# A change to a kernel

A Trainium2 kernel in Tile. Each change is traced through the code before it is run; then its result is given, and at the end why.

## The inputs

From the reference program:

~~~python
D_MODEL = 1024
BATCH = 1
SEQ = 256
DEPTH = 2
EPS = 1e-6
HG_HEADS = 4
HG_HEAD_DIM = 128
HG_DIM = HG_HEADS * HG_HEAD_DIM
GLA_HEADS = 4
GLA_DK = 64
GLA_DV = 128
GLA_KDIM = GLA_HEADS * GLA_DK
GLA_VDIM = GLA_HEADS * GLA_DV
GLA_RANK = 16
GLA_TAU = 16.0
LA_CHUNK = 64
NSA_HEADS = 8
NSA_KV_GROUPS = 2
NSA_REP = NSA_HEADS // NSA_KV_GROUPS
NSA_DH = 64
NSA_DIM = NSA_HEADS * NSA_DH
NSA_KV_DIM = NSA_KV_GROUPS * NSA_DH
CMP_STRIDE = 16
CMP_BLK = 2 * CMP_STRIDE
CMP_HID = 128
SLC_BLK = 64
N_SEL = 16
WIN = 512
Q_BLOCK = 128
ROPE_THETA = 500000.0
ROT_DIM = NSA_DH // 4
N_BRANCH = 3
FF_DIM = ((8 * D_MODEL // 3 + 255) // 256) * 256
IN_SPLITS = (HG_DIM, HG_DIM, HG_DIM, HG_DIM,
             GLA_KDIM, GLA_KDIM, GLA_VDIM, GLA_RANK, GLA_VDIM,
             NSA_DIM, NSA_KV_DIM, NSA_KV_DIM, NSA_KV_DIM, NSA_KV_DIM, NSA_KV_DIM, NSA_KV_DIM,
             3 * NSA_HEADS,
             N_BRANCH * D_MODEL)
IN_COLS = sum(IN_SPLITS)
CHUNK = 64
N_ODD = DEPTH // 2
def setup_inputs(seed=0):
    out = dict(first_inputs(seed))
    for name, value in second_inputs(seed + 1).items():
        if name != "x":
            out[name + "_2"] = value
    return out
def setup_inputs(seed=0):
    import zlib
    import numpy as np
    out = dict(_drawn_inputs(seed))
    spreads = {}
    factors = {'hg_lb': 2.908,
     'hg_norm_g': 4.204,
     'gla_norm_g': 3.474,
     'cmp_pos_k': 22.271,
     'pool_scale_2': 3.583,
     'rel_bias_2': 4.864,
     'ssm_conv_b_2': 5.849,
     'ssm_D_2': 3.702,
     'ssm_norm_w_2': 3.419,
     'moe_b_group_2': 17.644,
     'moe_b_expert_2': 22.626,
     'cmp_pos_v': 2.886,
     'norm2_g': 3.132}
    for name, (base, spread) in spreads.items():
        noise = np.random.default_rng([zlib.crc32(name.encode()), seed]).standard_normal(out[name].shape)
        drawn = base * np.exp(spread * noise) if base else spread * noise
        out[name] = __import__('jax').numpy.asarray(drawn.astype(out[name].dtype))
    for name, factor in factors.items():
        out[name] = (out[name] * factor).astype(out[name].dtype)
    return out
~~~

## The kernel

This version passes the check below. Parts that the changes do not touch are left out, as marked.

~~~python
from contextlib import ExitStack
import numpy as np
import concourse.bass as bass
import concourse.tile as tile
from concourse import mybir
from concourse._compat import with_exitstack
F32 = mybir.dt.float32
F32R = mybir.dt.float32r
BF16 = mybir.dt.bfloat16
U8 = mybir.dt.uint8
RATE, ARATE = 1.0, 0.7
AHK = 2
LATE = (("hf0", "hf1", "small"), ("hf0", "hf1"), ("q0",), (("dt",), ("b", 0)))
# ... lines 14 to 16 left out
OP = mybir.AluOpType
AX = mybir.AxisListType
PSUM = bass.MemoryType.PSUM
D = 1024
T = 256
KC = 8
FF = 2816
NEG = -1.0e30
# ... lines 25 to 33 stand in the diff
    o, d = 0, {}
    for n, w in items:
        d[n] = (o, w)
        o += w
    return d, o
_COFF, _CW = _offsets(_CONST)
_CR = _COFF["masks"][0]
def _constants():
    c = np.zeros((128, _CW), np.float32)
    def put(n, a):
        o, w = _COFF[n]
# ... lines 45 to 51 stand in the diff
    u, t = i[:, None], i[None, :]
    expo, masks = [], []
    for h in (64, 32, 16, 8, 4, 2, 1):
        mid = (t // (2 * h)) * 2 * h + h
# ... lines 56 to 62 left out
    put("expo", np.stack(expo, 1).astype(np.float32))
    put("masks", np.stack(masks, 1).astype(np.float32))
# ... lines 65 to 71 left out
    put("rope", rot.T)
    inv = np.float32(500000.0) ** (-np.arange(0, 16, 2, dtype=np.float32) / np.float32(16))
    ang = np.arange(256, dtype=np.float32)[None, :] * inv.astype(np.float32)[:, None]
    cos = np.ones((128, 256), np.float32)
# ... lines 76 to 80 left out
    put("cos", cos)
    put("sin", sin)
    put("causal", np.where(i[None, :] <= i[:, None], 0.0, NEG))
    put("chunk", np.where(i[None, :] // 64 <= (127 - i[:, None]) // 64, 0.0, NEG))
    n = np.arange(15)
    tt = np.arange(2)[None, :, None] * 128 + i[:, None, None]
    put("cmp_mask", np.where(n[None, None, :] * 16 + 31 <= tt, 0.0, NEG).astype(np.float32))
    put("cmp_ok", (tt[:, :, 0] >= 31).astype(np.float32))
    pool = np.zeros((128, 4, 384), np.float32)
    for g, w in enumerate((2, 4, 8, 16)):
        full = np.zeros((256, 256), np.float32)
        for tq in range(256):
            lo = max(0, tq - w + 1)
            full[lo:tq + 1, tq] = np.float32(1.0) / np.float32(min(tq + 1, w))
            full[tq, tq] -= 1.0
        pool[:, g, 0:256] = full[0:128]
        pool[:, g, 256:384] = full[128:256, 128:256]
    put("pool", pool)
# ... lines 99 to 104 stand in the diff
_VEC = [
    ("norm1_g", 16), ("norm2_g", 16), ("hg_lb", 8), ("hg_norm_g", 8), ("gla_norm_g", 8), ("final_norm_g", 8),
    ("c_2", 8), ("ada_b_2", 96), ("norm1_w_2", 16), ("norm2_w_2", 16), ("pool_scale_2", 4),
    ("ssm_conv_w_2", 128), ("ssm_conv_b_2", 32), ("ssm_norm_w_2", 16), ("final_norm_w_2", 8), ("ssm_D_2", 16),
# ... lines 109 to 113 left out
def _pack(inputs):
    v = np.zeros((128, _VW), np.float32)
    def put(n, a):
        o, w = _VOFF[n]
        v[:, o:o + w] = a
    for n, _ in _VEC:
        if n == "ssm_D_2":
            a = np.repeat(np.asarray(inputs[n]).reshape(-1), 64)
        elif n in ("pos_k", "pos_v"):
            a = np.asarray(inputs["cmp_" + n])
            put(n, a.reshape(2, 16, 128).transpose(2, 0, 1).reshape(128, 32))
            continue
        elif n == "moe_shift_b":
            a = np.asarray(inputs["ada_b_2"]).reshape(2, 6, 128, 8)[:, 3]
            put(n, a.transpose(1, 0, 2).reshape(128, 16))
# ... lines 129 to 131 left out
        put(n, a.reshape(-1, 128).T)
    mb = np.concatenate([np.asarray(inputs["moe_b_group_2"]).reshape(2, 4),
                         np.asarray(inputs["moe_b_expert_2"]).reshape(2, 32)], 1)
    row = np.concatenate([np.asarray(inputs["ssm_dt_bias_2"]).reshape(-1),
                          np.asarray(inputs["ssm_A_log_2"]).reshape(-1), mb.reshape(-1)])[None]
# ... lines 137 to 142 left out
def kernel_body(ctx: ExitStack, tc: tile.TileContext, A, out, parts=None, taps=None):
# ... lines 144 to 146 left out
    const = ctx.enter_context(tc.tile_pool(name="const", bufs=1))
    res = ctx.enter_context(tc.tile_pool(name="res", bufs=1))
    wr = ctx.enter_context(tc.tile_pool(name="wr", bufs=5))
    ws = ctx.enter_context(tc.tile_pool(name="ws", bufs=4))
    t4 = ctx.enter_context(tc.tile_pool(name="t4", bufs=20))
    t2 = ctx.enter_context(tc.tile_pool(name="t2", bufs=8))
    t1 = ctx.enter_context(tc.tile_pool(name="t1", bufs=10))
# ... lines 154 to 158 left out
    def T4(dt=F32, name="t4"):
        return t4.tile([128, 1024], dt, tag="t4", name=name)
    def T2(dt=F32, name="t2"):
        return t2.tile([128, 512], dt, tag="t2", name=name)
    def T1(dt=F32, name="t1"):
        return t1.tile([128, 256], dt, tag="t1", name=name)
    def PM():
        return pm.tile([128, 512], F32, tag="pm", name="pm")
    def PA():
        return pa.tile([128, 512], F32, tag="pa", name="pa")
    V, S, G, P = nc.vector, nc.scalar, nc.gpsimd, nc.tensor
    lut, turns = {"set": None}, {}
    SETS = {AF.Exp: (6, 0), AF.Ln: (6,), AF.Tanh: (0, 18), AF.Silu: (18,)}
# ... lines 172 to 184 left out
    def act(o, i, func, **kw):
        sets = SETS.get(func)
        if sets is None:
            return S.activation(o, i, func, **kw)
        if lut["set"] not in sets:
            use_tables(sets[0])
        t = turn_of()
        ins = S.activation(o, i, func, **kw)
        if t[0]:
            behind(ins.ins, [t[0]])
        t[1].append(ins.ins)
        return ins
    cst = const.tile([128, _CR], F32, name="cst")
    vec = const.tile([128, _VW], F32, name="vec")
    row = const.tile([128, _RW], F32, name="row")
    def C(n):
        o, w = _COFF[n]
        return cst[:, o:o + w]
    def C2(n, w):
        o, _ = _COFF[n]
        return cst[:, o:o + w]
    def VC(n, j=0, w=None):
        o, ww = _VOFF[n]
        return vec[:, o + j:o + (ww if w is None else j + w)]
# ... lines 209 to 215 stand in the diff
    for c in range(2):
        nc.sync.dma_start(xt[c], xin[:, c, :])
    use_tables(6)
    nc.scalar.dma_start(vec, A["vec"])
    nc.gpsimd.dma_start(row, A["row"].to_broadcast([128, _RW]))
    plan = []
    at = {"load": 0, "split": 0, "take": 0}
    live, raws = {}, {}
    def split(src, hi, lo):
        act(hi, src, AF.Copy)
        V.tensor_tensor(lo, src, hi.bitcast(F32), op=OP.subtract)
# ... lines 227 to 236 left out
    def emit_split(i):
        key, kc, n, _ = plan[i]
# ... lines 239 to 243 left out
        for k0 in range(0, kc, step):
            m = min(step, kc - k0)
            hi, lo = (ws.tile([128, 1024], F32R, tag=nm, name=nm)[:, 0:m * n].rearrange("p (k n) -> p k n", k=m) for nm in ("whi", "wlo"))
            split(r[:, k0:k0 + m, :], hi, lo)
            pieces.append((k0, m, hi, lo))
# ... lines 249 to 430 left out
    def mm3(ps, lh, rh, n, start=True, stop=True):
        total = 3 * n
        i = 0
        for a, b in ((0, 0), (0, 1), (1, 0)):
            for k in range(n):
                P.matmul(ps, lh(k)[a], rh(k)[b], start=(start and i == 0), stop=(stop and i == total - 1),
                         skip_group_check=True)
# ... lines 438 to 441 left out
        for q, (k0, m, hi, lo) in enumerate(w):
# ... lines 443 to 453 left out
    def prod_early(jobs, w, x, cost=0.0):
        first = True
        for p in range(2):
            for k0, m, *parts in w:
                for k in range(m):
                    for o, f in jobs:
                        lhsT, rhs = f(parts[p][:, k, :], x(k0 + k)[0])
                        P.matmul(o, lhsT, rhs, start=first, stop=False, skip_group_check=True)
                        first = False
        for q, (k0, m, hi, lo) in enumerate(w):
            for o, f in jobs:
                for k in range(m):
                    lhsT, rhs = f(hi[:, k, :], x(k0 + k)[1])
                    P.matmul(o, lhsT, rhs, start=False, stop=(q == len(w) - 1 and k == m - 1), skip_group_check=True)
            if cost:
                tick(cost * m)
    def cm_jobs(ps, n=2):
        return [(ps[:, i * 256:i * 256 + 256], lambda w, x, i=i: (w[:, i * 128:i * 128 + 128], x)) for i in range(n)]
    def cm2(w, h, early=False):
        ps = PM()
        (prod_early if early else prod)(cm_jobs(ps), w, h, cost=0.33)
        return ps
    def cm_small(w, h, n):
        ps = PM()
# ... lines 478 to 480 left out
        ps = PM()
        prod([(ps[:, t * 256:t * 256 + 256], lambda w, x, t=t: (x[:, t * 128:t * 128 + 128], w)) for t in range(2)], w, h, cost=0.33)
        return ps
    def rstd_tok(ps, n, scale):
        r, v, t = (t1.tile([128, 8], F32, tag="rtok", name=nm, bufs=8)[:, 0:n] for nm in ("rtok", "rv", "rt"))
        act(r, ps, AF.Ln, bias=eps[:, 0:1], scale=scale)
        act(r, r, AF.Exp, scale=-0.5)
        V.tensor_scalar(v, ps, scale, EPS, op0=OP.mult, op1=OP.add)
        newton(r, v, t)
        return r
    def newton(r, v, t):
        V.tensor_tensor(t, v, r, op=OP.mult)
        V.scalar_tensor_tensor(t, t, -0.5, r, op0=OP.mult, op1=OP.mult)
        V.scalar_tensor_tensor(r, t, 1.5, r, op0=OP.add, op1=OP.mult)
    def spread(r, n):
        ps = PA()
# ... lines 497 to 505 stand in the diff
            self.ps, self.g, self.sq = None, g, []
            use_tables(6)
        def add(self, j):
            sq = T2(name="sq")
            act(sq, flat(x[:, 2 * j:2 * j + 2, :]), AF.Square)
            self.sq += [(0, 2 * j + i, sq[:, i * 256:i * 256 + 256]) for i in range(2)]
            if self.g is not None:
                sq = T2(name="sq")
                for i in range(2):
                    act(sq[:, i * 256:i * 256 + 256], x[:, 2 * j + i, :], AF.Square, scale=self.g[:, 2 * j + i:2 * j + i + 1])
                    self.sq.append((256, 2 * j + i, sq[:, i * 256:i * 256 + 256]))
        def sums(self):
            if self.ps is None:
                self.ps = PA()
            for c, k, sq in self.sq:
                q = k % 4 * 32
                P.matmul(self.ps[q:q + 32, c:c + 256], ones[:, 0:32], sq, start=(k < 4 and c == 0), stop=(k >= 4), skip_group_check=True)
            self.sq = []
        def finish(self):
            self.sums()
            n = 256 if self.g is None else 512
            s = T2(name="nsum")[:, 0:n]
            act(s, self.ps[:, 0:n], AF.Copy)
            self.ps = PA()
            for i in range(n // 128):
                P.matmul(self.ps[:, i:i + 1], s[:, i * 128:i * 128 + 128], C("quads"))
        def tok(self):
            self.finish()
            return rstd_tok(self.ps[:, 0:2], 2, 1.0 / D)
        def all(self):
            return spread(self.tok(), 2)
        def twice(self):
            self.finish()
            r, v, t = (t1.tile([128, 8], F32, tag="rtok", name=nm, bufs=8)[:, 0:4] for nm in ("rtok", "rv", "rt"))
            V.tensor_scalar(v[:, 0:2], self.ps[:, 0:2], 1.0 / D, EPS, op0=OP.mult, op1=OP.add)
            V.tensor_scalar(t[:, 0:2], v[:, 0:2], EPS, None, op0=OP.mult)
            V.scalar_tensor_tensor(v[:, 2:4], self.ps[:, 2:4], 1.0 / D, t[:, 0:2], op0=OP.mult, op1=OP.add)
            act(r, v, AF.Ln)
# ... lines 544 to 546 left out
    class Gained:
        def __init__(self, g):
            self.g, self.hs = g, [[v3(T4(F32R, name="h_hl")) for _ in range(2)] for _ in range(2)]
        def add(self, j):
            for k in (2 * j, 2 * j + 1):
                hi, lo = self(k)
# ... lines 553 to 556 left out
    def norm_h(r, gcol, shift=None, mid=None):
        hs = [[v3(T4(F32R, name="h_hl")) for _ in range(2)] for _ in range(2)]
        hf = [T1(name="h") for _ in range(KC)]
        for k, h in enumerate(hf):
            hi = hs[k // 4][0][:, k % 4, :]
# ... lines 562 to 568 left out
        for k, h in enumerate(hf):
            hi, lo = hs[k // 4][0][:, k % 4, :], hs[k // 4][1][:, k % 4, :]
# ... lines 571 to 575 left out
    def gates_silu(dst_ap, ps_ap, n):
        th = T2(name="th")[:, 0:n]
        act(th, ps_ap, AF.Tanh, scale=0.5)
        V.scalar_tensor_tensor(dst_ap, th, 1.0, ps_ap, op0=OP.add, op1=OP.mult)
    def flat(ap):
        return ap.rearrange("p a t -> p (a t)")
    def v3(tl, n=4):
        return tl.rearrange("p (a t) -> p a t", a=n)
# ... lines 584 to 588 left out
    eps = const.tile([128, 1], F32, name="eps")
    V.memset(eps, EPS)
    ssq = t1.tile([128, 8], F32, tag="rtok", name="ssq", bufs=8)[:, 0:2]
    for c in range(2):
        act(T4(name="xsq"), xt[c], AF.Square, accum_out=ssq[:, c:c + 1])
    r_in = rstd_tok(ssq, 2, 1.0 / D)
    h_in = Gained(VC("norm1_g", 0, 8)) if "a0" in parts else None
    for k in range(0, KC, 2):
        ps = PA()
        for kk in range(2):
            for c in range(2):
                P.transpose(ps[:, kk * 256 + c * 128:kk * 256 + c * 128 + 128], xt[c][:, (k + kk) * 128:(k + kk) * 128 + 128], ident)
        if k < 4:
            V.tensor_copy(flat(x[:, k:k + 2, :]), ps)
        else:
            act(flat(x[:, k:k + 2, :]), ps, AF.Copy)
# ... lines 605 to 608 left out
    tmpc = [T4(name="tmpc") for _ in range(3)]
    mo, eo = _COFF["masks"][0], _COFF["expo"][0]
    nc.gpsimd.dma_start(tmpc[0][:, 0:704], A["consts"][:, mo:mo + 704])
    nc.gpsimd.dma_start(tmpc[1], A["consts"][:, eo:eo + 1024])
    nc.gpsimd.dma_start(tmpc[2][:, 0:128], A["consts"][:, eo + 1024:eo + 1152])
    masks_u = const.tile([128, 448], U8, name="masks_u")
    G.tensor_copy(masks_u, tmpc[0][:, 0:448])
# ... lines 616 to 621 stand in the diff
    ident_b = const.tile([128, 128], BF16, name="ident_b")
    G.tensor_copy(ident_b, ident)
    count_b = const.tile([128, 2, 128], BF16, name="count_b")
    G.tensor_copy(count_b[:, 0, :], C("tris"))
    G.memset(count_b[:, 1, :], 1.0)
    causal_b = const.tile([128, 128], BF16, name="causal_b")
    G.tensor_copy(causal_b, tmpc[0][:, 448:576])
    chunk_b = const.tile([128, 128], BF16, name="chunk_b")
    G.tensor_copy(chunk_b, tmpc[0][:, 576:704])
    cact = const.tile([128, 8], F32, name="cact")
    mods = {l: res.tile([128, 48], F32, name=f"mod{l}") for l in range(2) if f"b{l}" in parts}
    moe_shift = {l: res.tile([128, 8], F32, name=f"mshift{l}") for l in mods}
    def ada_start():
        cc = VC("c_2")
        act(cact, cc, AF.Tanh, scale=0.5)
        V.scalar_tensor_tensor(cact, cact, 1.0, cc, op0=OP.add, op1=OP.mult)
        V.tensor_scalar(cact, cact, 0.5, None, op0=OP.mult)
    accs = []
    def ada_v(l, g, r):
        acc = T1(name="aacc")
        V.tensor_scalar(acc, r[:, 0, :], cact[:, 0:1], None, op0=OP.mult)
        for k in range(1, KC):
            V.scalar_tensor_tensor(acc, r[:, k, :], cact[:, k:k + 1], acc, op0=OP.mult, op1=OP.add)
            if k % 2:
                yield 0.7
        accs.append((l, g, acc))
        if g % 4 == 3 or g == 23:
            some = list(accs)
            accs.clear()
            ps = PA()
            for q, (_, _, acc) in enumerate(some):
                P.matmul(ps[q * 32:q * 32 + 32, 0:256], ones[:, 0:32], acc, start=True, stop=True, skip_group_check=True)
            n = len(some)
            sm = T1(name="asum")
            act(sm[0:n * 32, :], ps[0:n * 32, 0:256], AF.Copy)
# ... lines 657 to 665 stand in the diff
                V.tensor_tensor(cut.rearrange("p (q k) -> p q k", k=8), sm.rearrange("p (q k) -> p q k", k=8), C("fold").unsqueeze(2).to_broadcast([128, 32, 8]), op=OP.mult)
                V.tensor_reduce(m, cut.rearrange("p (q k) -> p k q", k=8), axis=AX.X, op=OP.add)
                V.tensor_tensor(m, m, VC("moe_shift_b", l * 8, 8), op=OP.add)
            yield 0.3
    def shifted(out, keys, shift, name, vector=False):
        for key in keys:
            r = raws[key]
            w = r.shape[2]
            m = min(w, 128)
            if vector:
                acc = T1(name="sacc")[:, 0:w]
# ... lines 677 to 680 left out
            for i in range(w // m):
                if vector:
                    P.matmul(ps[0:m, i:i + 1], acc[:, i * m:i * m + m], ones[:, 0:1])
                for k in range(0 if vector else KC):
                    P.matmul(ps[0:m, i:i + 1], r[:, k, i * m:i * m + m], shift[:, k:k + 1], start=(k == 0), stop=(k == KC - 1), skip_group_check=True)
            out[key] = res.tile([128, 2], F32, name=f"{name}{len(out)}")
            V.tensor_copy(out[key][0:m, 0:w // m], ps[0:m, 0:w // m])
    def late(ps, r, bias):
        t, o = T2(name="late"), T2(name="lateb")
        V.tensor_tensor(v3(t, 2), v3(ps, 2), r.unsqueeze(1).to_broadcast([128, 2, 256]), op=OP.mult)
        for i in range(2):
            act(o[:, i * 256:i * 256 + 256], t[:, i * 256:i * 256 + 256], AF.Identity, bias=bias[:, i:i + 1])
# ... lines 693 to 695 left out
        V.scalar_tensor_tensor(g, mod[:, off:off + 8], 1.0, VC(wname, l * 8, 8), op0=OP.add, op1=OP.mult)
        return g
    def gated_attention(cs, hpc, q, k, lg_hi, lg_lo, v, ob):
        dk = 128 // hpc
# ... lines 700 to 705 stand in the diff
            return [a[:, :, j * 128:j * 128 + 128] for j in range(4)] + [b[:, :, j * 128:j * 128 + 128] for j in range(3)]
        for c in cs:
            ex = [T4(name="ex") for _ in range(2)]
            for half in range(2):
                for tt in range(2):
                    ps = PA()
                    o = half * (512 + tt * 128)
                    for i, lg in enumerate((lg_hi, lg_lo)):
                        P.matmul(ps, lg[:, tt, c * 128:c * 128 + 128], expo_r[:, o:o + 512], start=(i == 0), stop=(i == 1))
                    act(ex[half][:, tt * 512:tt * 512 + 512], ps, AF.Exp)
# ... lines 716 to 735 stand in the diff
                    P.matmul(ps[:, ts], k[pr, c, ts], q[pr, c, ts])
                P.matmul(ps[:, 256:384], suf[pr], pre[pr])
# ... lines 738 to 757 stand in the diff
                act(ob[:, H, :], po[:, 0:256], AF.Copy)
                yield 0.6
    def head_norm(lanes, gname, l, ob):
        for g in lanes:
            yield from g
        ps = PA()
        for i in range(2):
# ... lines 765 to 776 stand in the diff
            yield 0.8
    def zipped(*gens):
        gens = list(gens)
        while gens:
            for g in list(gens):
                try:
                    yield next(g)
                except StopIteration:
                    gens.remove(g)
    def softmax_rows(ps_ap, p_ap, scale_ap):
        st = t1.tile([128, 4], F32, tag="st", name="st", bufs=12)
        V.tensor_reduce(st[:, 0:1], ps_ap, axis=AX.X, op=OP.max, negate=True)
        act(p_ap, ps_ap, AF.Exp, bias=st[:, 0:1], accum_out=st[:, 1:2])
# ... lines 790 to 793 left out
    lbv = const.tile([128, 4, 5], F32, name="lbv")
    dl = lbv[:, :, 0]
    def lower_bounds():
        lb0, lb1 = VC("hg_lb", 0, 4), VC("hg_lb", 4, 4)
        tc.keep_in_program_order(V.tensor_tensor(dl, lb1, lb0, op=OP.subtract))
        act(lbv[:, :, 1], dl, AF.Abs)
        act(lbv[:, :, 1], lbv[:, :, 1], AF.Exp, scale=-1.0)
        act(lbv[:, :, 1], lbv[:, :, 1], AF.Ln, bias=1.0)
        V.scalar_tensor_tensor(lbv[:, :, 2], dl, 0.0, lbv[:, :, 1], op0=OP.min, op1=OP.subtract)
        V.tensor_tensor(lbv[:, :, 3], lbv[:, :, 2], dl, op=OP.subtract)
        act(lbv[:, :, 4], lbv[:, :, 3], AF.Exp)
        V.tensor_scalar(lbv[:, :, 4], lbv[:, :, 4], 0.5, None, op0=OP.mult)
    LOGLB, HALF1MLB = lbv[:, :, 2], lbv[:, :, 4]
    def rope(ps_ap, dst, n, sc):
        raw = T2(name="rraw")[:, 0:n * 256]
        act(raw, ps_ap, AF.Copy, scale=sc)
        pr = PA()
        for i in range(n):
            P.matmul(pr[:, i * 256:i * 256 + 256], C("rope"), raw[:, i * 256:i * 256 + 256])
        tmp = v3(T2(name="rtmp")[:, 0:n * 256], n)
        V.tensor_tensor(tmp, v3(pr[:, 0:n * 256], n), C("sin").unsqueeze(1).to_broadcast([128, n, 256]), op=OP.mult)
        d3 = v3(dst, n)
        V.tensor_tensor(d3, v3(raw, n), C("cos").unsqueeze(1).to_broadcast([128, n, 256]), op=OP.mult)
        V.tensor_tensor(d3, d3, tmp, op=OP.add)
    def compress(src, pos, w1, w2, name, ret):
# ... lines 819 to 824 left out
        for gg in range(2):
            pr = slice(gg * 64, gg * 64 + 64)
# ... lines 827 to 836 left out
        ps = PA()
# ... lines 838 to 849 left out
        V.tensor_tensor(t, u, u, op=OP.mult)
        V.tensor_scalar(t, t, 0.044715, 1.0, op0=OP.mult, op1=OP.add)
        V.tensor_tensor(t, t, u, op=OP.mult)
        act(t, t, AF.Tanh, scale=0.7978845608028654)
        V.tensor_scalar(t, t, 1.0, 0.5, op0=OP.add, op1=OP.mult)
        V.tensor_tensor(u, t, u, op=OP.mult)
        yield 1.0
        ps3 = PA()
        if name == "k":
            kc = t1.tile([128, 32], F32, tag="kc", name="kc", bufs=1)
            G.memset(kc, 0.0)
            for gg in range(2):
                pr = slice(gg * 64, gg * 64 + 64)
# ... lines 863 to 873 left out
    def nsa(l, qn, nkc, nvc, kv, gt, yn):
# ... lines 875 to 881 left out
        for tt in range(2):
# ... lines 883 to 908 left out
        def cmp_out(r, pcs):
            pos[r] = PM()
            rs = slice(r * 32, r * 32 + 32)
# ... lines 912 to 914 left out
        def scores(r, b):
            pss, ps_ = [PA() for _ in range(2)], []
            for tt in range(2):
                o, n = tt * 128, 128 * (tt + 1)
                for gg in range(2):
                    pr = slice(gg * 64, gg * 64 + 64)
# ... lines 921 to 932 left out
        def turn(ps_):
            ts_ = []
            for p in ps_:
                pt = PA()
                for i in range(3):
                    P.transpose(pt[:, i * 128:i * 128 + 128], p[:, i * 128:i * 128 + 128], ident)
                pts = T2(name="pts")[:, 0:384]
# ... lines 940 to 973 left out
    def block_a(l, r, hx):
# ... lines 975 to 1006 left out
        act(spa, spa, AF.Exp, scale=-1.0)
        act(spa, spa, AF.Ln, bias=1.0)
        V.scalar_tensor_tensor(lfa, hfa, 0.0, spa, op0=OP.min, op1=OP.subtract)
        V.scalar_tensor_tensor(spa, hfa, 0.0, spa, op0=OP.max, op1=OP.add)
        kh = v3(T4(name="kh"))
        act(flat(kh), spa, AF.Exp, scale=-1.0)
# ... lines 1013 to 1031 left out
        for tt in range(2):
# ... lines 1033 to 1036 left out
        ps = PA()
        for tt in range(2):
# ... lines 1039 to 1041 left out
        act(lae, lae, AF.Exp, scale=-1.0)
        act(lae, lae, AF.Ln, bias=1.0)
        V.scalar_tensor_tensor(la, ps, 0.0, lae, op0=OP.min, op1=OP.subtract)
# ... lines 1045 to 1049 left out
        ps = PA()
        for tt in range(2):
# ... lines 1052 to 1064 left out
        for nm, dst, sc in (("gq", qg, 0.125), ("gk", kg, 1.0)):
# ... lines 1066 to 1078 left out
        ps = cm2(W("nc"), h)
# ... lines 1080 to 1082 left out
        for nm, kd, vd in (("ns", nks, vs), ("nw", nkw, vw)):
# ... lines 1084 to 1088 left out
            pt = PA()
# ... lines 1090 to 1112 left out
        for y, on, sg in ((yh, on_h, sgh), (yg, on_g, sgo)):
# ... lines 1114 to 1165 left out
        hx, bias = None, {}
# ... lines 1167 to 1194 left out
    class Tokens:
        def __init__(self, l, mod):
# ... lines 1197 to 1204 left out
            for k in range(KC):
                P.matmul(ps[:, 0:36], shift[:, k:k + 1].to_broadcast([128, 128]), w[:, k, :], start=(k == 0), stop=(k == KC - 1))
            self.bias = t1.tile([128, 36], F32, tag="rbias", name="rbias", bufs=1)
            V.tensor_tensor(self.bias, ps[:, 0:36], ROW("moe_b")[:, l * 36:l * 36 + 36], op=OP.add)
            self.lg, self.xt = None, []
        def turned(self, j):
# ... lines 1211 to 1215 left out
            self.xt.append(T2(name="xt"))
            for tt in range(2):
                d = slice(tt * 256, tt * 256 + 256)
                act(self.xt[j][:, d].rearrange("p (b i a) -> p i b a", b=8, i=2), ps[:, d].rearrange("p (i b a) -> p i b a", i=2, b=8), AF.Copy)
        def logits(self, j):
            if self.lg is None:
                self.lg = PA()
            for k in (2 * j, 2 * j + 1):
                for tt in range(2):
                    P.matmul(self.lg[:, tt * 36:tt * 36 + 36], x[:, k, tt * 128:tt * 128 + 128], self.w[:, k, :], start=(k + tt == 0), stop=(k == KC - 1), skip_group_check=True)
    def out_proj(name, kc, rhs, gate, toks):
# ... lines 1227 to 1239 left out
                V.scalar_tensor_tensor(xs, ps[:, i * 256:i * 256 + 256], gate[:, 2 * g + i:2 * g + i + 1], xs, op0=OP.mult, op1=OP.add)
            nrm.add(g)
        ahead()
        toks.turned(3)
# ... lines 1244 to 1249 stand in the diff
            if i < 4:
                st1[i] = []
                pss = [PA() for _ in range(2)]
                for tt in range(2):
                    o, n = tt * 128, 128 * (tt + 1)
                    for j in range(2):
                        pr = slice(j * 64, j * 64 + 64)
                        P.matmul(pss[j][:, o:o + n], q[pr, i, tt * 128:tt * 128 + 128], k[pr, i, 0:n], start=(tt == 0), stop=False, skip_group_check=True)
                for j in range(2):
                    for tt in range(2):
                        P.matmul(pss[j][:, tt * 256:tt * 256 + 128], ident_b, chunk_b, start=False, stop=True, skip_group_check=True)
                for j in range(2):
                    hd = 2 * i + j
                    p = T2(name="pp")[:, 0:384]
                    for tt in range(2):
                        o, n = tt * 128, 128 * (tt + 1)
                        bias = bias0[:, hd, :] if tt == 0 else bias1[hd // 4][:, hd % 4, :]
                        V.tensor_tensor(p[:, o:o + n], pss[j][:, o:o + n], bias, op=OP.add)
                        softmax_rows(p[:, o:o + n], p[:, o:o + n], None)
                    st1[i].append(p)
                yield 2.0
            if 1 <= i <= 4:
                st2[i - 1] = []
# ... lines 1273 to 1284 stand in the diff
                c = i - 2
                pts = st2.pop(c)
                po = PA()
                for s in range(2):
                    for j in range(2):
                        pr = slice(j * 64, j * 64 + 64)
                        hs = slice((2 * c + j) * 64, (2 * c + j) * 64 + 64)
                        P.matmul(po[pr, s * 128:256], v[:, s, hs], pts[j][:, s * 256:s * 256 + 256 - s * 128], start=(s == 0), stop=(s == 1), skip_group_check=True)
                split(po[:, 0:256], mi[0][1][:, c, :], mi[1][1][:, c, :])
                yield 1.2
    def mix_layer(l, mod, r, after, hx, bias):
        pws = [T4(name="poolc")[:, 0:768].rearrange("p (g t) -> p g t", g=2) for _ in range(2)]
# ... lines 1297 to 1299 left out
        pool_w = T2(name="pool_w").rearrange("p (g d) -> p g d", g=4)
# ... lines 1301 to 1303 left out
        nc.gpsimd.dma_start(bias0, bass.AP(tensor=rel.tensor, offset=129, ap=[[1, 128], [513, 8], [1, 128]]))
        bias1 = [T4(name="bias1").rearrange("p (h s) -> p h s", h=4) for _ in range(2)]
        for i in range(2):
            nc.gpsimd.dma_start(bias1[i], bass.AP(tensor=rel.tensor, offset=1 + i * 4 * 513, ap=[[1, 128], [513, 4], [1, 256]]))
        lates = {}
        if hx:
            r1 = T1(name="r1")
            act(r1, r, AF.Copy)
# ... lines 1312 to 1317 left out
        q, k = v3(T4(name="q")), v3(T4(name="k"))
        u, v = (T4(name=nm).rearrange("p (a t) -> p a t", a=2) for nm in ("u", "v"))
        for g in range(2):
            n = f"q{g}"
            if n in lates:
                ps = late(lates[n], r, bias["mix", n])
            else:
# ... lines 1325 to 1332 stand in the diff
            act(flat(k[:, 2 * g:2 * g + 2, :]), ps, AF.Copy)
        for g in range(2):
            ps = tm2(take("mix", f"v{g}"), h)
            ada_at("mix", f"v{g}")
            act(v[:, :, g * 256:g * 256 + 256], ps.rearrange("p (a t) -> p a t", a=2), AF.Copy)
        mi = [[v3(T4(F32R, name="mi")) for _ in range(2)] for _ in range(2)]
        sides.append(chunk_attention(q, k, v, bias0, bias1, mi))
        weave["rate"] = 2.0
        for g in range(2):
            ps = tm2(take("mix", f"u{g}"), h)
            ada_at("mix", f"u{g}")
            act(u[:, :, g * 256:g * 256 + 256], ps.rearrange("p (a t) -> p a t", a=2), AF.Copy)
        pls = []
        for g in range(4):
            ps = PA()
            P.matmul(ps[:, 0:256], u[:, 0, g * 128:g * 128 + 128], pws[g // 2][:, g % 2, 0:256], start=True, stop=False, skip_group_check=True)
            P.matmul(ps[:, 128:256], u[:, 1, g * 128:g * 128 + 128], pws[g // 2][:, g % 2, 256:384], start=False, stop=True, skip_group_check=True)
            pl = T1(name="pl")
            act(pl, ps[:, 0:256], AF.Copy)
            pls.append(pl)
            tick(0.7)
        for g in range(4):
            ps2 = PA()
            P.matmul(ps2[:, 0:256], pool_w[:, g, :], pls[g])
            po = T1(name="plo")
            V.tensor_scalar(po, ps2[:, 0:256], VC("pool_scale_2", g, 1), None, op0=OP.mult)
            split(po, mi[0][0][:, g, :], mi[1][0][:, g, :])
# ... lines 1360 to 1365 left out
    def ssm_heads(gp, ahl, cb, xs, xd):
        for ch in range(4):
            gi = ch // 2
            cbg = cb[:, gi * 384:gi * 384 + 384]
# ... lines 1370 to 1394 left out
            for s in range(2):
                for j in range(2):
                    pr = slice(j * 64, j * 64 + 64)
# ... lines 1398 to 1406 left out
    def ssm_layer(l, mod, r, hx, bias):
# ... lines 1408 to 1423 left out
        def conv(key, tile0, dst, tanh):
            ps = late(lates[key], r, bias[key]) if key in lates else cm2(take(*key), h, early=(key == ("ssm", "c", 0)))
            pv = ps.rearrange("p (a t) -> p a t", a=2)
# ... lines 1427 to 1440 left out
        ps = PA()
        for tt in range(2):
# ... lines 1443 to 1449 left out
        act(de, de, AF.Exp, scale=-1.0)
        act(na, ROW("ssm_A_log_2"), AF.Exp)
        act(de, de, AF.Ln, bias=1.0)
        V.scalar_tensor_tensor(dt, dt, 0.0, de, op0=OP.max, op1=OP.add)
        V.scalar_tensor_tensor(a, dt, -1.0, na.unsqueeze(1).to_broadcast([128, 2, 32]), op0=OP.mult, op1=OP.mult)
        split(a, ahl[:, 0], ahl[:, 1])
        V.tensor_scalar(dt, dt, 0.5, None, op0=OP.mult)
        cb = []
        for g in range(8):
# ... lines 1459 to 1464 left out
            V.tensor_tensor(d[:, 0:256], ps[:, 0:256], C2("tri", 256), op=OP.mult)
            V.tensor_tensor(d[:, 256:384], ps[:, 256:384], C("tri"), op=OP.mult)
# ... lines 1467 to 1469 left out
        for gp in range(4):
            t = v3(T4(name="xs"))
# ... lines 1472 to 1475 left out
            for tt in range(2):
                ps = PA()
                for c in range(4):
                    P.transpose(ps[:, c * 128:c * 128 + 128], t[:, c, tt * 128:tt * 128 + 128], ident)
                V.tensor_tensor(d[:, tt, :].rearrange("p (h d) -> p h d", h=8), ps.rearrange("p (h d) -> p h d", h=8),
                                dt[:, tt, gp * 8:gp * 8 + 8].unsqueeze(2).to_broadcast([128, 8, 64]), op=OP.mult)
# ... lines 1482 to 1485 left out
        y = [[None] * 4 for _ in range(2)]
        def finish(gp, sz):
            V.scalar_tensor_tensor(flat(sz), flat(xs[gp]), 0.5, flat(sz), op0=OP.mult, op1=OP.mult)
            yield 1.1
            ps = PA()
            for gi in range(2):
# ... lines 1492 to 1502 stand in the diff
            for c in range(4):
                V.scalar_tensor_tensor(sz[:, c, :], sz[:, c, :], VC("ssm_norm_w_2", gp * 4 + c, 1), rs[:, c // 2 * 256:c // 2 * 256 + 256], op0=OP.mult, op1=OP.mult)
            split(flat(sz), flat(y[0][gp]), flat(y[1][gp]))
            yield 2.0
        for gp in range(4):
            sz = v3(T4(name="sz"))
# ... lines 1509 to 1515 left out
    def moe_layer(l, mod, r, toks):
        def R(n, name, dt=F32):
            return t1.tile([128, 2, n], dt, tag=f"r{n}" if dt == F32 else f"b{n}", name=name, bufs=8 if n <= 8 and dt == F32 else 1)
        def b3(ap, n):
            return ap.to_broadcast([128, 2, n])
        lg = R(36, "lg36")
        for tt in range(2):
            V.scalar_tensor_tensor(lg[:, tt, :], toks.lg[:, tt * 36:tt * 36 + 36], r[:, tt:tt + 1], toks.bias, op0=OP.mult, op1=OP.add)
        ht = [[T4(F32R, name="ht") for _ in range(2)] for _ in range(2)]
# ... lines 1525 to 1529 left out
        for j, tt in pieces:
            act(hv(0, j, tt), xv(j, tt), AF.Copy, scale=r[:, tt:tt + 1])
        def first_max(vals, n, desc, dt=F32):
# ... lines 1533 to 1535 left out
            V.tensor_tensor(eq, eq, desc.unsqueeze(1).to_broadcast([128, 2, n]), op=OP.mult)
# ... lines 1537 to 1541 left out
        ps = PA()
# ... lines 1543 to 1550 left out
                V.tensor_tensor(sel[:, tt], C("iota").unsqueeze(1).to_broadcast([128, 4, 128]),
                                slot[:, tt, :].unsqueeze(2).to_broadcast([128, 4, 128]), op=OP.is_equal)
        sel = T4(F32R, name="sel").rearrange("p (a g s) -> p a g s", a=2, g=4)
        select(sel)
        for j, tt in pieces:
# ... lines 1556 to 1558 left out
        V.tensor_tensor(ge, gl, b3(gm, 4), op=OP.subtract)
        act(ge, ge, AF.Exp)
        V.tensor_reduce(gs, ge, axis=AX.X, op=OP.add)
# ... lines 1562 to 1569 left out
        V.scalar_tensor_tensor(es2, oh1, NEG, es, op0=OP.mult, op1=OP.add)
        m2, oh2 = first_max(es2, 8, C("desc8"))
        p2, w1 = R(1, "p2"), R(1, "w1")
        V.tensor_tensor(p2, m2, m1, op=OP.subtract)
        act(p2, p2, AF.Exp)
        V.tensor_scalar(w1, p2, 1.0, None, op0=OP.add)
        V.reciprocal(w1, w1)
        V.tensor_tensor(w1, w1, gval, op=OP.mult)
        V.tensor_tensor(p2, p2, w1, op=OP.mult)
        V.tensor_tensor(oh1, oh1, b3(w1, 8), op=OP.mult)
        V.tensor_tensor(oh2, oh2, b3(p2, 8), op=OP.mult)
        V.tensor_tensor(oh1, oh1, oh2, op=OP.add)
        comb = t1.tile([128, 2, 4, 8], F32, tag="comb", name="comb", bufs=1)
        V.tensor_tensor(comb, oh1.unsqueeze(2).to_broadcast([128, 2, 4, 8]), ohk.unsqueeze(3).to_broadcast([128, 2, 4, 8]), op=OP.mult)
# ... lines 1584 to 1603 left out
        def turn_back(sel):
            selT = T4(F32R, name="selT").rearrange("p (g t) -> p g t", g=4)
            for g0 in range(0, 4, 2):
                pt = PA()
# ... lines 1608 to 1618 left out
        def turned(hd):
            pt = PA()
# ... lines 1621 to 1640 left out
        side, yps, w2s, gates, hds = {}, {}, {}, {}, {}
        later, bias = [], {}
# ... lines 1643 to 1676 left out
        ps = PA()
        for tt in range(2):
# ... lines 1679 to 1684 left out
        def overflow():
            with tc.If(most > 128):
# ... lines 1687 to 1691 left out
                for g in range(4):
# ... lines 1693 to 1702 left out
                    for e in range(8):
                        E = g * 8 + e
                        ps = PM()
                        for k0 in range(0, KC, 4):
# ... lines 1707 to 1709 left out
                            hl = [T4(F32R, name="ohl").rearrange("p (k n) -> p k n", k=4) for _ in range(2)]
# ... lines 1711 to 1716 left out
                        hl = [T4(F32R, name="ohl") for _ in range(2)]
# ... lines 1718 to 1755 left out
    r, h, bias = spread(r_in, 2), h_in, None
    for l in range(2):
        if f"a{l}" in parts:
            nrm, h, bias = block_a(l, r, h)
# ... lines 1760 to 1768 left out
    after = lambda: None
# ... lines 1770 to 1778 left out
    for l in range(2):
        if f"b{l}" in parts:
# ... lines 1781 to 1784 left out
            r, h, bias = moe_layer(l, mod, r, toks)
# ... lines 1786 to 1811 left out
_OUTS = [((1, 256, 1024), "float32")]
# ... lines 1813 to 1817 left out
def kernel(**inputs):
# ... lines 1819 to 1825 left out
    shape, dtype = _OUTS[0]
# ... lines 1827 to 1831 left out
~~~

## The check

Each version is built for the chip and then run in the instruction-level simulator with its race detector on. The run must end, and the outputs must be finite and agree with the reference within bounds. A version can fail by a data race, a semaphore race, a deadlock, NaN or inf, wrong values, a read of memory that it has not written, or a refusal by the build. The simulator fills memory that was never written with NaN and refuses most reads of bytes that still belong to an earlier tile. Tile gives a tile its slot at its first write; tiles of one tag take their slots in the order in which the code first writes them, while other ready work may be reordered; a deadlock over slots is found when the kernel is built.

## Change 1, to the kernel above

~~~diff
--- before.py
+++ after.py
@@ -25,9 +25,9 @@
 OFF = 4096.0
 EPS = 1e-6
 _CONST = [
-    ("ident", 128), ("tri", 128), ("ones", 128), ("flip", 128), ("tris", 128),
+    ("ident", 128), ("tri", 128), ("ones", 128), ("tris", 128),
     ("rope", 128), ("cos", 256), ("sin", 256), ("cmp_mask", 30), ("cmp_ok", 2),
-    ("iota", 128), ("quads", 1), ("fold", 32), ("desc4", 4), ("desc8", 8),
+    ("iota", 128), ("quads", 1), ("fold", 32), ("half", 2), ("desc4", 4), ("desc8", 8),
     ("masks", 7 * 64), ("causal", 128), ("chunk", 128), ("expo", 9 * 128), ("pool", 4 * 384),
 ]
 def _offsets(items):
@@ -45,7 +45,6 @@
         c[: a.shape[0], o:o + w] = a.reshape(a.shape[0], w)
     i = np.arange(128)
     put("ident", np.eye(128))
-    put("flip", np.eye(128)[::-1])
     put("ones", np.ones((128, 128)))
     put("tri", (i[:, None] <= i[None, :]))
     put("tris", (i[:, None] < i[None, :]))
@@ -99,6 +98,7 @@
     put("iota", np.broadcast_to(OFF + i[None, :], (128, 128)).astype(np.float32))
     put("quads", (i % 32 == 0)[:, None])
     put("fold", i[:, None] % 32 == np.arange(32)[None, :])
+    put("half", i[:, None] // 64 == np.arange(2)[None, :])
     put("desc4", np.broadcast_to(4.0 - np.arange(4)[None, :], (128, 4)).astype(np.float32))
     put("desc8", np.broadcast_to(8.0 - np.arange(8)[None, :], (128, 8)).astype(np.float32))
     return c
@@ -209,7 +209,7 @@
     def ROW(n):
         o, w = _ROFF[n]
         return row[:, o:o + w]
-    ident, flip, ones = C("ident"), C("flip"), C("ones")
+    ident, ones = C("ident"), C("ones")
     xin = A["x"].rearrange("b (c p) d -> p (b c) d", p=128)
     xt = [T4(name="xt") for _ in range(2)]
     nc.scalar.dma_start(cst[:, 0:384], A["consts"][:, 0:384])
@@ -497,9 +497,27 @@
         for i in range(n):
             P.matmul(ps[:, i * 128:i * 128 + 128], r[:, i:i + 1].to_broadcast([128, 128]), ident)
         return ps[:, 0:n * 128]
-    def tok_sums(ps, c, sq, start, stop):
-        for tt in range(2):
-            P.matmul(ps[:, c + tt:c + tt + 1], sq[:, tt * 128:tt * 128 + 128], ones[:, 0:1], start=start and tt == 0, stop=stop, skip_group_check=True)
+    def row_sums(ps, q, sq, start=True, stop=True):
+        P.matmul(ps[q * 32:q * 32 + 32, 0:256], ones[:, 0:32], sq, start=start, stop=stop, skip_group_check=True)
+    def rstd_rows(ps, n, scale):
+        m = n * 32
+        hl = T2(F32R, name="rhl")
+        hi, lo = hl[0:m, 0:256], hl[0:m, 256:512]
+        w, r = T2(name="rw"), T1(name="rr")[0:m, :]
+        v, t = w[0:m, 0:256], w[0:m, 256:512]
+        act(r, ps[0:m, 0:256], AF.Ln, bias=eps[0:m, 0:1], scale=scale)
+        act(r, r, AF.Exp, scale=-0.5)
+        V.tensor_scalar(v, ps[0:m, 0:256], scale, EPS, op0=OP.mult, op1=OP.add)
+        newton(r, v, t)
+        split(r, hi, lo)
+        return hi, lo
+    def spread_rows(hl, q0, n=2):
+        ps = PA()
+        for i in range(n):
+            rs = slice((q0 + i) * 32, (q0 + i) * 32 + 32)
+            for s in range(2):
+                P.matmul(ps[:, i * 256:i * 256 + 256], quads_r[rs, 0:1].to_broadcast([32, 128]), hl[s][rs, :], start=(s == 0), stop=(s == 1))
+        return ps
     x = res.tile([128, KC, T], F32, name="x")
     class Norm:
         def __init__(self, g=None):
@@ -616,6 +634,8 @@
     expo_r = const.tile([128, 9 * 128], F32R, name="expo_r")
     G.tensor_copy(expo_r[:, 0:1024], tmpc[1])
     G.tensor_copy(expo_r[:, 1024:1152], tmpc[2][:, 0:128])
+    quads_r = const.tile([128, 1], F32R, name="quads_r")
+    G.tensor_copy(quads_r, C("quads"))
     ones_r = const.tile([128, 128], F32R, name="ones_r")
     G.tensor_copy(ones_r, ones)
     tri_r, diag_r = expo_r[:, 1024:1152], expo_r[:, 512:640]
@@ -657,9 +677,9 @@
             yield 0.5
             pt = PA()
             for i in range(2):
-                P.matmul(pt[:, i * 4:i * 4 + n], sm[0:n * 32, i * 128:i * 128 + 128], ident[0:n * 32, 0:n * 32:32])
+                P.transpose(pt[:, i * 128:i * 128 + n * 32], sm[0:n * 32, i * 128:i * 128 + 128], ident[0:n * 32, 0:n * 32])
             c = 2 * some[0][1]
-            V.tensor_tensor(mods[l][:, c:c + 2 * n].rearrange("p (q i) -> p i q", i=2), pt[:, 0:8].rearrange("p (i q) -> p i q", i=2)[:, :, 0:n],
+            V.tensor_tensor(mods[l][:, c:c + 2 * n].rearrange("p (q i) -> p i q", i=2), pt[:, 0:256].rearrange("p (i q r) -> p i q r", i=2, r=32)[:, :, 0:n, 0],
                             VC("ada_b_2", l * 48 + c, 2 * n).rearrange("p (q i) -> p i q", i=2), op=OP.add)
             if c == 24:
                 cut, m = T1(name="acut"), moe_shift[l]
@@ -700,6 +720,8 @@
         HS = (64, 32, 16, 8, 4, 2, 1)
         def side(ap, h, s):
             return ap.rearrange("p a (b r i) -> p a b r i", r=2, i=h)[:, :, :, s, :]
+        def tiles(sc):
+            return sc.rearrange("p (a t) -> p a t", a=2)[:, :, 0:128]
         def levels(ex):
             a = ex[0].rearrange("p (a t) -> p a t", a=2)
             b = ex[1][:, 128:896].rearrange("p (a t) -> p a t", a=2)
@@ -716,20 +738,31 @@
                 yield 1.2
             lv = levels(ex)
             k2, q2 = (a[:, c, :].rearrange("p (a t) -> p a t", a=2) for a in (k, q))
+            if hpc == 2:
+                qm = [T1(name="qm") for _ in range(2)]
+                for j in range(2):
+                    V.tensor_scalar(qm[j], q[:, c, :], C("half")[:, j:j + 1], None, op0=OP.mult)
+                bd = [T4(name="bd").rearrange("p (l a e t) -> p l a e t", l=4, a=2, e=2) for _ in range(2)]
             for j, h in enumerate(HS):
-                for s, o in ((0, k2), (1, q2)):
-                    e = side(lv[j], h, s)
-                    V.tensor_tensor(e, e, side(o, h, s), op=OP.mult)
+                e = side(lv[j], h, 0)
+                V.tensor_tensor(e, e, side(k2, h, 0), op=OP.mult)
+                e = side(lv[j], h, 1)
+                if hpc == 1:
+                    V.tensor_tensor(e, e, side(q2, h, 1), op=OP.mult)
+                else:
+                    for i in range(2):
+                        V.tensor_tensor(bd[j // 4][:, j % 4, :, i].rearrange("p a (b i) -> p a b i", i=h), e, side(qm[i].rearrange("p (a t) -> p a t", a=2), h, 1), op=OP.mult)
                 yield 0.4
             suf, pre = ex[1][:, 0:128], ex[1][:, 896:1024]
             V.tensor_tensor(suf, suf, k[:, c, 0:128], op=OP.mult)
             V.tensor_tensor(pre, pre, q[:, c, 128:256], op=OP.mult)
             yield 0.4
+            scs = []
             for j in range(hpc):
                 pr = slice(j * dk, j * dk + dk)
-                H = c * hpc + j
                 sc = T2(name="sc")
-                sc2 = sc.rearrange("p (a t) -> p a t", a=2)[:, :, 0:128]
+                scs.append(sc)
+                sc2 = tiles(sc)
                 ps = PA()
                 for tt in range(2):
                     ts = slice(tt * 128, tt * 128 + 128)
@@ -738,20 +771,30 @@
                 V.tensor_tensor(sc2, ps[:, 0:256].rearrange("p (a t) -> p a t", a=2), ident.unsqueeze(1).to_broadcast([128, 2, 128]), op=OP.mult)
                 act(sc[:, 128:256], ps[:, 256:384], AF.Copy)
                 yield 0.9
-                for l0, l1 in ((0, 4), (4, 7)):
-                    ps = PA()
-                    for l in range(l0, l1):
-                        for tt in range(2):
-                            o = (l - l0) * 128 + tt * 64
-                            m = 64 if l == 0 else 128
-                            P.matmul(ps[0:m, o:o + 64].rearrange("p (b i) -> p b i", i=HS[l]), lv[l][pr, tt, 0:m], side(lv[l], HS[l], 1)[pr, tt])
-                    if l0 == 0:
-                        act(sc2[0:64, :, 64:128], ps[0:64, 0:128].rearrange("p (a i) -> p a i", a=2), AF.Copy)
-                    for l in range(max(l0, 1), l1):
-                        h, o = HS[l], (l - l0) * 128
-                        V.copy_predicated(side(sc2, h, 1), masks_u[:, l * 64:l * 64 + 64].rearrange("p (b i) -> p b i", i=h).unsqueeze(1).to_broadcast([128, 2, 64 // h, h]),
-                                          ps[:, o:o + 128].rearrange("p (a b i) -> p a b i", a=2, i=h))
-                    yield 0.9
+            n = 4 // hpc
+            for l0 in range(0, 7, n):
+                ls = range(l0, min(l0 + n, 7))
+                ps = PA()
+                pv = ps.rearrange("p (l a e t) -> p l e a t", l=n, a=2, e=hpc)
+                for l in ls:
+                    m = 64 if l == 0 else 128
+                    for tt in range(2):
+                        o = ((l - l0) * 2 + tt) * 64 * hpc
+                        if hpc == 1:
+                            P.matmul(ps[0:m, o:o + 64].rearrange("p (b i) -> p b i", i=HS[l]), lv[l][:, tt, 0:m], side(lv[l], HS[l], 1)[:, tt])
+                        else:
+                            P.matmul(ps[0:m, o:o + 128], lv[l][:, tt, 0:m], bd[l // 4][:, l % 4, tt].rearrange("p e t -> p (e t)"))
+                for l in ls:
+                    h = HS[l]
+                    for j in range(hpc):
+                        if l == 0:
+                            act(tiles(scs[j])[0:64, :, 64:128], pv[0:64, 0, j], AF.Copy)
+                        else:
+                            V.copy_predicated(side(tiles(scs[j]), h, 1), masks_u[:, l * 64:l * 64 + 64].rearrange("p (b i) -> p b i", i=h).unsqueeze(1).to_broadcast([128, 2, 64 // h, h]),
+                                              pv[:, l - l0, j].rearrange("p a (b i) -> p a b i", i=h))
+                yield 0.9
+            for j, sc in enumerate(scs):
+                H = c * hpc + j
                 po = PA()
                 P.matmul(po[:, 0:256], v[:, 0, H * 128:H * 128 + 128], sc[:, 0:256], start=True, stop=False, skip_group_check=True)
                 P.matmul(po[:, 128:256], v[:, 1, H * 128:H * 128 + 128], sc[:, 256:384], start=False, stop=True, skip_group_check=True)
@@ -765,12 +808,12 @@
             sq = T2(name="osq")
             act(sq, flat(ob[:, 2 * i:2 * i + 2, :]), AF.Square)
             for j in range(2):
-                tok_sums(ps, (2 * i + j) * 2, sq[:, j * 256:j * 256 + 256], i + j == 0, True)
+                row_sums(ps, 2 * i + j, sq[:, j * 256:j * 256 + 256])
             yield 0.6
-        r = rstd_tok(ps[:, 0:8], 8, 1.0 / 128)
+        r = rstd_rows(ps, 4, 1.0 / 128)
         yield 1.0
         for i in range(2):
-            rs = spread(r[:, 4 * i:4 * i + 4], 4)
+            rs = spread_rows(r, 2 * i)
             yield 1.0
             for H in (2 * i, 2 * i + 1):
                 V.scalar_tensor_tensor(ob[:, H, :], ob[:, H, :], VC(gname, l * 4 + H, 1), rs[:, (H % 2) * 256:(H % 2) * 256 + 256], op0=OP.mult, op1=OP.mult)
@@ -1244,6 +1287,8 @@
         nrm.sums()
         toks.logits(3)
         return nrm.tok()
+    def backwards(ap, n):
+        return bass.AP(tensor=ap.tensor, offset=ap.offset + 127, ap=[list(ap.ap[0]), [128, n], [-1, 128]])
     def chunk_attention(q, k, v, bias0, bias1, mi):
         st1, st2 = {}, {}
         for i in range(6):
@@ -1273,12 +1318,12 @@
                 for j, p in enumerate(st1.pop(i - 1)):
                     pt = PA()
                     for b in range(3):
-                        P.matmul(pt[:, b * 128:b * 128 + 128], p[:, b * 128:b * 128 + 128], flip)
+                        P.transpose(pt[:, b * 128:b * 128 + 128], p[:, b * 128:b * 128 + 128], ident)
                     pts = T2(name="pts")[:, 0:384]
                     if j:
-                        act(pts, pt[:, 0:384], AF.Copy)
+                        act(backwards(pts, 3), v3(pt[:, 0:384], 3), AF.Copy)
                     else:
-                        V.tensor_copy(pts, pt[:, 0:384])
+                        V.tensor_copy(backwards(pts, 3), v3(pt[:, 0:384], 3))
                     st2[i - 1].append(pts)
                 yield 1.5
             if i >= 2:
@@ -1325,8 +1370,7 @@
                 ps = cm2(take("mix", n), h, early=True)
                 ada_at("mix", n)
             qd = flat(q[:, 2 * g:2 * g + 2, :])
-            qrev = bass.AP(tensor=qd.tensor, offset=qd.offset + 127, ap=[list(qd.ap[0]), [128, 4], [-1, 128]])
-            V.tensor_scalar(qrev, v3(ps), 0.125, None, op0=OP.mult)
+            V.tensor_scalar(backwards(qd, 4), v3(ps), 0.125, None, op0=OP.mult)
         for g in range(2):
             ps = cm2(take("mix", f"k{g}"), h)
             ada_at("mix", f"k{g}")
@@ -1492,11 +1536,11 @@
                 sq = T2(name="ssq")
                 act(sq, flat(sz[:, 2 * gi:2 * gi + 2, :]), AF.Square)
                 for c in range(2):
-                    tok_sums(ps, gi * 2, sq[:, c * 256:c * 256 + 256], gi + c == 0, c == 1)
+                    row_sums(ps, gi, sq[:, c * 256:c * 256 + 256], c == 0, c == 1)
             yield 1.5
-            r = rstd_tok(ps[:, 0:4], 4, 1.0 / 256)
+            r = rstd_rows(ps, 2, 1.0 / 256)
             yield 1.0
-            rs = spread(r, 4)
+            rs = spread_rows(r, 0)
             yield 1.0
             for s in range(2):
                 y[s][gp] = v3(T4(F32R, name="ys"))
~~~

### Trace

1. Hunks in order.
 - `_CONST`: drops "flip" (128 columns), adds "half" (2); both sit before "masks", so `_CR` shrinks by 126.
 - `put("flip")` goes, `put("half")` comes; the `flip` alias goes.
 - `tok_sums` becomes `row_sums`, `rstd_rows`, `spread_rows`: one `PA()` bank, T2/T1 tiles, F32R hi/lo.
 - `quads_r` [128,1] F32R is added.
 - `ada_v`: two matmuls against strided `ident` become transposes into `pt[:, 0:256]`.
 - `gated_attention`: `qm` (2 T1), `bd` (2 T4), two `sc` alive, levels for both heads in one matmul.
 - `head_norm` and ssm `finish` use the row forms.
 - `chunk_attention`: flip matmul becomes transpose plus reversed write through `backwards`; the q write uses the same helper.

2. Constants. `cst[:, 0:384]` is still ident, tri, ones. "half" compares [128,1]//64 with [1,2], giving [128,2]. The loads of later columns are in left-out lines; "half" lies below `_CR` like "quads", which the same `cst` serves. Whether an unseen line still names `flip` cannot be told.

3. `ada_v`. At n=4: `sm[0:128, i*128:...]` goes to `pt[:, i*128:i*128+128]`, i=0 at columns 0..127, i=1 at 128..255. The view (i q r) with r=32 takes columns 0, 32, 64, 96 and 128, 160, ...; row q*32 of `sm` lands there, as the old strided identity picked. Does n<4 read unwritten columns? `[:, :, 0:n, 0]` stops at n. Closed.

4. `backwards`. The old product gave pt[m,n]=p[127-n,m]. The transpose gives p[n,m] at column n, and the destination starts at +127 with steps [128,3],[-1,128], so column n goes to 127-n within each block: equal. The last block begins at 256+127=383, inside 384. `v3(...,3)` is [128,3,128] on both sides. ScalarE and VectorE read PSUM and write F32 SBUF, both legal. For q, n=4 ends at 511. Closed.

5. `gated_attention`, hpc=2. `bd` is 4*2*2*64=1024 columns. j=0: `bd[0][:,0]`; j=3: `bd[0][:,3]`; j=6: `bd[1][:,2]`. `bd[1][:,3]` is never written; is it read? `l` reaches 6 only, so no. The rhs `(e t)` is 128 columns, output at o=((l-l0)*2+tt)*128: l=0,tt=1 gives 128; l=1,tt=1 gives 384..511, one bank. View (l a e t) agrees. `qm[j]` is zero outside head j's 64 partitions, so K=128 sums only that head.
 Side 1 of `lv` is no longer scaled by q and enters the stationary operand as plain exponentials. Do those rows reach `sc`? They become output rows of side 1, which `masks_u` excludes; for l=0 only rows 0..63 are computed and read. Level 6 is the last, l0=6 alone, within the bank. Closed.

6. hpc=1: n=4, e=1, o=((l-l0)*2+tt)*64, l=3,tt=1 gives 448..511. Same layout as before, with `pv` carrying e=1. Closed.

7. Slots. Two `sc` live longer, two `qm` are new, and `bd` takes 2 of 20 "t4" slots. The number of T4 tiles alive in `block_a` stands in left-out lines, so no total can be formed and no cycle is shown.

8. `row_sums`. The four groups write `ps[0:32]`, `[32:64]`, `[64:96]`, `[96:128]`, columns 0:256, K=128. The Trainium skill's PSUM page lets different quadrants of one bank be touched together, and `first_mm` clears only the written quadrant. In ssm, c=0 starts and c=1 stops one group per quadrant. Closed.

9. `rstd_rows`. m=128 or 64; all VectorE operands start at partition 0. `hi` is written by Copy, `lo` by VectorE, both in F32R. Every row of a 32-row group is equal, and `quads_r` has its 1 at row 0 of each group, so the matmul selects one row. Values are right in arithmetic.

10. `spread_rows`, the read side: `quads_r[rs, 0:1].to_broadcast([32,128])` with `hl[s][rs, :]`. For q0=0: i=0 has rs=0:32, i=1 has rs=32:64. Both outputs are `ps[:, i*256:...]` on all 128 partitions of one `PA()` bank: columns 0:256, then 256:512. Issue order: (i=0,s=0), (0,1), (1,0), (1,1).
 Does anything separate (0,1) from (1,0)? They contract over K=32 rows in different 32-row groups of the array. The Trainium skill's TensorE page says that such matmuls at distinct row groups run concurrently, starting about 4 ns apart, each streaming 256 columns here. Its PSUM page says that different row tiles cannot access one bank at the same time, that software must synchronise them, and that two such writes into one bank × quadrant raise the collision. Disjoint columns do not help, since the rule goes by bank × quadrant.
 Could Tile order them? Two TensorE instructions get queue order only, and across row tiles that is not enough. No wait, other engine, or full-height matmul lies between (0,1) and (1,0) in the loop.

11. Does the rest of the kernel keep that separation? `chunk_attention` uses `pss[j]`, one bank per 64-row half, and the diagonal part of `gated_attention` takes a new `PA()` for each j. The old `spread` contracted over all 128 rows. So the shared bank enters with this helper.

12. The other callers repeat it. `head_norm` with q0=2: rs=64:96 and 96:128 into one bank. ssm `finish` with q0=0: rows 0:32 and 32:64. Every enabled block with these norms issues the pair.

13. Ranking. Steps 3 to 6 and 8 to 9 close on indices; step 7 stays open for lack of lines. Step 10 occurs on any schedule where the four matmuls follow each other, and the first `head_norm` reaches it. Forecast: the check should report unordered PSUM writes from two row tiles into one bank. The remaining doubt is whether the detector models that overlap, since the sums themselves are right.

Verdict before the run: it fails with a data race (chance of passing: 27 in 100).

### Result

The version failed with a data race.

~~~text
PsumBankConflict: PSUM bank conflict (core 0): PE WRITE(pa_1461) and the earlier PE WRITE(pa_1461) both use PSUM bank 5, partitions 0-31, and nothing orders them: the earlier instruction is PE instruction #836 and engine PE is only synchronized with PE instructions through #818. PSUM collision: two Tensor Engine matmuls from different row tiles (stationary operands at SBUF partitions 0 and 32, tiling mode 32x128) write the same PSUM bank quadrant (partitions 0-127 and 0-127) without ordering. The PE array runs different row tiles of one tiling mode concurrently; on trn2 this is NRT error 1004 (PSUM_COLLISION) at 4 or more fp32 columns per matmul and silently wrong sums at 1-2 columns.
Prior Instruction I-1463 :  PE Matmult wait:S[DVE_49]>=183 out=[dt.float32@pa_1461_set:[[512, 128], [1, 256]]] in=[dt.float32r@rhl_1436_set+256:[[512, 32], [1, 256]], dt.float32r@quads_r_185_set:[[1, 32], [0, 128]]] start_tensor_calc=False stop_tensor_calc=True tile_size=(32, 128) tile_position=(0, 0) 
Current Instruction I-1464 :  PE Matmult out=[dt.float32@pa_1461_set+256:[[512, 128], [1, 256]]] in=[dt.float32r@rhl_1436_set+16384:[[512, 32], [1, 256]], dt.float32r@quads_r_185_set+32:[[1, 32], [0, 128]]] start_tensor_calc=True stop_tensor_calc=False tile_size=(32, 128) tile_position=(32, 0) 
~~~

## Trying a fix

Step 10 found this: in `spread_rows`, I-1463 (#836, tile position (0, 0)) is pair (0,1), I-1464 (position (32, 0)) is (1,0), both into `pa_1461`, bank 5. One row tile for every product, selected by one-hot columns, also mends step 12's callers and keeps their `rs` layout.

~~~diff
--- before.py
+++ after.py
@@ -515,7 +515,8 @@
         ps = PA()
         for i in range(n):
-            rs = slice((q0 + i) * 32, (q0 + i) * 32 + 32)
+            m = hl[0].shape[0]
+            pick = quads_r[0:m, q0 + i:q0 + i + 1].to_broadcast([m, 128])
             for s in range(2):
-                P.matmul(ps[:, i * 256:i * 256 + 256], quads_r[rs, 0:1].to_broadcast([32, 128]), hl[s][rs, :], start=(s == 0), stop=(s == 1))
+                P.matmul(ps[:, i * 256:i * 256 + 256], pick, hl[s], start=(s == 0), stop=(s == 1))
         return ps
     x = res.tile([128, KC, T], F32, name="x")
@@ -635,6 +636,6 @@
     G.tensor_copy(expo_r[:, 0:1024], tmpc[1])
     G.tensor_copy(expo_r[:, 1024:1152], tmpc[2][:, 0:128])
-    quads_r = const.tile([128, 1], F32R, name="quads_r")
-    G.tensor_copy(quads_r, C("quads"))
+    quads_r = const.tile([128, 4], F32R, name="quads_r")
+    G.tensor_copy(quads_r, ident[:, 0:128:32])
     ones_r = const.tile([128, 128], F32R, name="ones_r")
     G.tensor_copy(ones_r, ones)
~~~

All four products now contract from partition 0 over the same 128 rows, or 64 in the ssm `finish`, so one row tile writes the bank in queue order. Column q of `quads_r` holds its single 1 at row 32q, and every row of `hl` is written and finite, so the sums stay exact. No PSUM bank or pool slot is added; `quads_r` grows by three columns. A later fault hidden behind the first conflict, in the `bd` levels or the reversed writes, is the main remaining risk. Chance of passing: 85 in 100.

The patched version passed the check.

The pass confirms that one row tile per `spread_rows` call removes the conflict, in `head_norm` and in the ssm `finish`; the patched version was not run on a chip. It cures the fault without an added wait and keeps the row-form norms. It gives up the concurrency of two 32-row tiles. A separate `PA()` tile for each `i` is the other place to mend, with both callers' `rs` indexing changed.

## Why change 1 failed

The deciding rule is on the PSUM page of the Trainium skill: different row tiles may not access one bank at the same time, and software must order them; queue order alone does not. Before the change, the full-height contraction in `spread` kept its matmuls in one row tile. A chip would meet this fault: that page measured error 1004 at four or more fp32 columns per matmul, and each matmul here writes 256.

The trace in hindsight. The forecast was right. Step 10 decided it, and the pair it named is the one in the message.

Deciding steps that hold: 8, 10, 11 and 12. Recounted: `bd` 4·2·2·64=1024 columns; last reversed block 256+127=383; l=3, tt=1 at hpc=1 starts at 448.

Step 7 left the T4 slots open because of left-out lines, and step 2 left open an unseen use of `flip`. The failing version was built and ran as far as this conflict, which settles the slot deadlock, and the patched version, which leaves those lines alone, passed, which settles the rest. Step 13's doubt whether the detector models row tiles is settled by the message.

To carry over. When matmuls are narrowed to different row slices of their operands, so that they run in different row tiles of one tiling mode, check whether they write the same PSUM bank × quadrant: such row tiles need separate banks or quadrants, or an ordering between them, even at disjoint columns.
